# A change to a kernel

A Trainium2 kernel in raw Bass. Each change is traced through the code before it is run; then its result is given, and at the end why.

## The inputs

From the reference program:

~~~python
D_MODEL = 1024
BATCH = 1
SEQ = 512
DEPTH = 2
DEC_BATCH = 8
DEC_SEQ = 1
PAST_LEN = 4096
PAGE_SIZE = 128
MIX_WIDTH = D_MODEL
A_WIDTH = MIX_WIDTH // 2
B_WIDTH = MIX_WIDTH - A_WIDTH
HEAD_DIM = 128
A_HEADS = A_WIDTH // HEAD_DIM
B_HEADS = B_WIDTH // HEAD_DIM
CONV_W = 4
CHUNK = 64
ROPE_BASE = 10000.0
EPS = 1e-6
L2_EPS = 1e-6
FF_RAW = -(-8 * D_MODEL // 3)
D_FF = -(-FF_RAW // 256) * 256
IN_SIZES = (3 * A_WIDTH, A_WIDTH, A_HEADS, A_HEADS, B_WIDTH, B_WIDTH, B_WIDTH, B_WIDTH)
IN_WIDTH = sum(IN_SIZES)
kernel_name = "hybrid_gdn_retention_decoder_step"
_drawn_inputs = setup_inputs
def setup_inputs(seed: int = 0) -> dict:
    key = jax.random.key(seed)
    ks = jax.random.split(key, 20)
    f32 = jnp.float32
    nrm = lambda k, s, sc: jax.random.normal(k, s, f32) * sc
    return {
        "x_prompt": nrm(ks[0], (BATCH, SEQ, D_MODEL), 1.0),
        "x_sample": nrm(ks[1], (DEC_BATCH, DEC_SEQ, D_MODEL), 1.0),
        "state_conv": nrm(ks[2], (DEPTH, DEC_BATCH, CONV_W - 1, 3 * A_WIDTH), 1.0),
        "state_gdn": nrm(ks[3], (DEPTH, DEC_BATCH, A_HEADS, HEAD_DIM, HEAD_DIM), 0.5),
        "state_ret": nrm(ks[4], (DEPTH, DEC_BATCH, B_HEADS, HEAD_DIM, HEAD_DIM), 1.0),
        "w_in": nrm(ks[5], (DEPTH, D_MODEL, IN_WIDTH), D_MODEL ** -0.5),
        "conv_w": nrm(ks[6], (DEPTH, CONV_W, 3 * A_WIDTH), CONV_W ** -0.5),
        "a_log": jnp.log(jax.random.uniform(ks[7], (DEPTH, A_HEADS), f32, 1.0, 16.0)),
        "dt_bias": nrm(ks[8], (DEPTH, A_HEADS), 0.1),
        "gdn_norm_w": 1.0 + nrm(ks[9], (DEPTH, HEAD_DIM), 0.02),
        "ret_norm_w": 1.0 + nrm(ks[10], (DEPTH, HEAD_DIM), 0.02),
        "w_out": nrm(ks[11], (DEPTH, MIX_WIDTH, D_MODEL), MIX_WIDTH ** -0.5),
        "norm_mix_pre": 1.0 + nrm(ks[12], (DEPTH, D_MODEL), 0.02),
        "norm_mix_post": 1.0 + nrm(ks[13], (DEPTH, D_MODEL), 0.02),
        "norm_ffn_pre": 1.0 + nrm(ks[14], (DEPTH, D_MODEL), 0.02),
        "norm_ffn_post": 1.0 + nrm(ks[15], (DEPTH, D_MODEL), 0.02),
        "w_gate_up": nrm(ks[16], (DEPTH, D_MODEL, 2 * D_FF), D_MODEL ** -0.5),
        "w_down": nrm(ks[17], (DEPTH, D_FF, D_MODEL), D_FF ** -0.5),
    }
def setup_inputs(seed=0):
    import zlib
    import numpy as np
    out = dict(_drawn_inputs(seed))
    spreads = {}
    factors = {}
    for name, (base, spread) in spreads.items():
        noise = np.random.default_rng([zlib.crc32(name.encode()), seed]).standard_normal(out[name].shape)
        drawn = base * np.exp(spread * noise) if base else spread * noise
        out[name] = __import__('jax').numpy.asarray(drawn.astype(out[name].dtype))
    for name, factor in factors.items():
        out[name] = (out[name] * factor).astype(out[name].dtype)
    return out
~~~

## The kernel

This version passes the check below. Parts that the changes do not touch are left out, as marked.

~~~python
import math
import concourse.bass as bass
import numpy as np
from concourse import mybir
from contextlib import ExitStack
def trunk(nc, xT, w_slabs, w_ba, w_rows, dt_bias, a_log, conv_hist, state_gdn, state_ret, c_f32, c_rope,
          c_mask, yT, conv_tail, gdn_prompt, ret_prompt, gdn_sample, ret_sample, a_tmp, x_tmp):
    fp32 = mybir.dt.float32
    fp32r = mybir.dt.float32r
    bf16 = mybir.dt.bfloat16
    ALU = mybir.AluOpType
    ACT = mybir.ActivationFunctionType
    P = 128
    KT = 8
    H = 4
# ... lines 16 to 18 left out
    FT = 22
    DEPTH = w_slabs.shape[0]
    SLABS = w_slabs.shape[1]
    D = KT * P
# ... lines 23 to 26 left out
    HC = HALF + NBH
# ... lines 28 to 30 left out
    EPS = 1e-6
# ... lines 32 to 34 left out
    NS, NW = 2, 3
    S_OR, S_OG, S_GU, S_DN = 32, 36, 40, 84
    T_OR, T_OG, T_GU, T_DN, TILES = 32, 40, 48, 92, 100
    assert SLABS == S_DN + KT * FT // 8
    C_ID, C_ONE, C_LE, C_GT = 0, P, 2 * P, 3 * P
# ... lines 40 to 47 left out
    R_MPRE, R_MPOST, R_FPRE, R_FPOST = 0, KT, 2 * KT, 3 * KT
    R_CONV = 4 * KT
    R_GN = R_CONV + CW * QKV
    R_RN = R_GN + 1
    NR = R_RN + 1
# ... lines 53 to 57 left out
    with ctx:
# ... lines 59 to 62 left out
        hT = sb("hT", [P, KT, 2, HC])
# ... lines 64 to 66 left out
        Wh = sb("Wh", [P, NW, KT, P], fp32r)
        Wl = sb("Wl", [P, NW, KT, P], fp32r)
        Xh = sb("Xh", [P, KT, 2, HC], fp32r)
        wba = sb("wba", [P, DEPTH, KT, 2 * H])
        wb2 = sb("wb2", [P, KT, 4 * H], fp32r)
        prm = sb("prm", [P, DEPTH, NR])
        histT = sb("histT", [P, DEPTH, QKV, NB, CW - 1])
        rb = sb("rb", [P, 2, HC])
        sqb = sb("sqb", [P, 2, 2 * HC])
# ... lines 76 to 111 left out
        HF = 2 * HC
# ... lines 113 to 120 left out
        Xl = at("Xl", XL0, 0, [P, KT, 2, HC], fp32r)
        fT = at("fT", XL0, 0, [P, KT, 2, HC])
        rope = at("rope", RP0, 0, [P, 2, 2, HC])
        dst = at("dst", RP0, 0, [P, 2, 4, P])
        upd = at("upd", UP0, 0, [P, 2, HC])
        ss = at("ss", UP0, 0, [P, 2, HC])
# ... lines 127 to 167 left out
        S = at("S", A0, o, [P, H, P])
# ... lines 169 to 172 left out
        actH = at("actH", A0, 0, [P, FT, 2, HC], fp32r)
        actL = at("actL", A0, FT * HF, [P, FT, 2, HC], fp32r)
# ... lines 175 to 180 left out
        PS = ctx.enter_context(nc.psum_tensor("PS", [P, 8, 512], fp32))
        def bank4(i):
            return PS[:, i, :].rearrange("p (h n) -> p h n", h=H)
        def pj(slot):
            return PS[:, 2 * slot:2 * slot + 2, 0:HC]
        B_BA, B_G, B_ST, B_SD, B_DR, B_DG, B_QK, B_DN = 0, 64, 96, 128, 192, 224, 288, 352
        ident = cf[:, C_ID:C_ID + P]
        ones = cf[:, C_ONE:C_ONE + P]
# ... lines 189 to 191 left out
        sqh = sqb[:].rearrange("p s (a n) -> p s a n", a=2)
# ... lines 193 to 196 left out
        def mT(k):
            return mT0[:, k] if k < H else mT1[:, k - H]
# ... lines 199 to 204 left out
        def flat2(ap):
            return ap.rearrange("p a b -> p (a b)")
# ... lines 207 to 209 left out
            return i // 2, slice((i % 2) * P, (i % 2 + 1) * P)
        names = (
# ... lines 212 to 220 stand in the diff
            "k3_ready nrR_pre srf_ready gate_up "
            "hi_split sq_ready rb_ready xh_ready gate_exp eg_ready rk_ready oR_ready oRsq_ready gB_ready silu_done sqk_ready tap_ready kst_ready "
            "kt_ready stat_exp dk_ready nrR_ready gZ_ready wT_ready vn_ready osq_ready orms_ready cath_ready "
            "catRh_ready drms_ready dcath_ready gate_silu ah_ready f_ready "
            "x_zeroed mtk_ready kc_ready kd_ready s_decayed "
            "dve_step act_step pool_step").split()
        s = {n: sem(n) for n in names}
        class Steps:
# ... lines 229 to 234 left out
                self.n += 1
                ins.then_inc(self.own, 1)
# ... lines 237 to 242 stand in the diff
                last = 8 * (n - S_DN) + 7
                if (last + 1) % FT:
                    eng.wait_ge(s["slab_part"], l * 20 + (n - S_DN - (n - S_DN > 10)) + 1)
                    return
                t = T_DN + last // FT
            elif n >= S_GU:
                t = n - S_GU + T_GU
            elif n >= S_OR:
                t = T_OR + 2 * (n - S_OR) + 1
            else:
# ... lines 253 to 258 stand in the diff
                l, n = divmod(G, SLABS)
                if G >= NS:
                    sp.wait_ge(s["lo_split"], G - NS + 1)
                sp.dma_start(stage[:, G % NS], w_slabs[l, n].rearrange("p (k n) -> p k n", k=KT)).then_inc(s[f"slab{G % NS}_loaded"], 16)
            def x_part(i):
                sp.dma_start(hT[:, 2 * i:2 * i + 2], xT[:, 2 * i:2 * i + 2]).then_inc(s[f"x{i}_loaded"], 16)
            x_part(0)
            sp.dma_start(prm[:], w_rows).then_inc(s["row_loaded"], 16)
            slab(0)
            sp.dma_start(cf[:], c_f32).then_inc(s["const_loaded"], 16)
# ... lines 269 to 279 left out
            for l in range(DEPTH):
                for n in range(SLABS):
# ... lines 282 to 293 left out
                    if n == 28:
                        sp.wait_ge(s["xq_stored"], (l + 1) * 32)
                        sp.wait_ge(s["x_zeroed"], (l + 1) * 2)
                        for i, x in enumerate((Xinv, XT)):
                            for d in range(NBK):
                                r = slice(d * BL, (d + 1) * BL)
                                sp.dma_start(x[r, :, :, r].rearrange("p c h j -> p (c h) j"), x_tmp[l, i, :, d].rearrange("c r j -> r c j")).then_inc(s["x_loaded"], 16)
                    if n == 42:
                        sp.wait_ge(s["silu_done"], (l + 1) * QKV)
                        sp.dma_start(conv_tail[l], tailT[:]).then_inc(s["tail_stored"], 16)
                    if n == 44:
                        sp.wait_ge(s["s_ready"], (l + 1) * NC)
                        sp.dma_start(gdn_prompt[l], S[:]).then_inc(s["state_stored"], 16)
                        sp.wait_ge(s["srf_ready"], l + 1)
# ... lines 308 to 321 stand in the diff
                w = (u // 2 + H) % (2 * H) if reading else u // 2
                src = (state_gdn if w < H else state_ret)[l, w % H, :, 4 * (u % 2):4 * (u % 2) + 4, :]
                n = l * 16 + (u // 2) + (0 if reading else 8)
                pool.dma_start(dst[:, u % 2], src).then_inc(s[f"dst{u % 2}_loaded"], 16)
            def store_state(l, u):
                w = u // 2
                pool.wait_ge(s["dst_new"], l * 16 + u + 1)
                to = (gdn_sample if w < H else ret_sample)[l, w % H, :, 4 * (u % 2):4 * (u % 2) + 4, :]
                pool.dma_start(to, dst[:, u % 2]).then_inc(s[f"dst{u % 2}_stored"], 16)
# ... lines 331 to 389 left out
        def _(pe):
            mm, tr = nc.tensor.matmul, nc.tensor.transpose
            pe.wait_ge(s["const_loaded"], 32)
            def mm6(slot, ws, pos, xh, xl, first, last):
                for w, x in ((Wh, xh), (Wh, xl), (Wl, xh)):
# ... lines 395 to 428 stand in the diff
                        t, j = divmod(at_step[0], KT)
                        at_step[0] += 1
# ... lines 431 to 434 left out
                        if j == KT - 1:
                            ins.then_inc(s["tile_done"], 1)
                def out_tiles(i0, i1, s0, t0, k0):
                    for i in range(i0, i1):
                        if i % 2 == 0:
                            wait_slab(l, s0 + i // 2)
                        wait_tile(l, t0 + i)
                        for j in range(H):
                            ins = mm6(i % 2, (l * SLABS + s0 + i // 2) % NW, (i % 2) * H + j, Xh[:, k0 + j], Xl[:, k0 + j], j == 0, j == H - 1)
                        ins.then_inc(s["tile_done"], 1)
                def ret_a(c):
# ... lines 446 to 452 stand in the diff
                    cs = slice(c * P, (c + 1) * P)
                    for h in range(H):
# ... lines 455 to 459 left out
                    ins.then_inc(s["rtr_mm"], 1)
                def ret_b(c):
                    cs = slice(c * P, (c + 1) * P)
                    pe.wait_ge(s["rk_ready"], l * NC + c + 1)
# ... lines 464 to 578 left out
                def products(c):
# ... lines 580 to 587 left out
                        pe.wait_ge(s["decode_read"], l + 1)
                    cs = slice(c * P, (c + 1) * P)
# ... lines 590 to 596 stand in the diff
                        mm(PS[0:4 * H, 6 + a, 0:HC], wb2[:, j, :], Xh[:, j, a, :], start=j == 0, stop=False)
                        ins = mm(PS[0:2 * H, 6 + a, 0:HC], wb2[:, j, 0:2 * H], Xl[:, j, a, :], start=False, stop=j == KT - 1)
                ins.then_inc(s["ba_done"], 1)
                proj(3 * KT)
                pe.wait_ge(s["badiag_ready"], l + 1)
                for c in range(NC):
                    mm(PS[:, 7, B_BA + c * 2 * H:B_BA + (c + 1) * 2 * H], ba16[:, c // 2, (c % 2) * P:(c % 2 + 1) * P], cf[0:4 * H, C_E8:C_E8 + 2 * H], start=True, stop=True)
                mm(PS[:, 6, 0:NB * 2 * H], cf[0:4 * H, C_ONE:C_ONE + P], bad[:].rearrange("a b n -> a (b n)"), start=True, stop=True).then_inc(s["bad_done"], 1)
# ... lines 605 to 727 left out
                out_tiles(5, 7, S_OR, T_OR, H)
                pe.wait_ge(s["cat_done"], l * NC + NC - 1)
                out_rows(NC - 1)
# ... lines 731 to 746 stand in the diff
                        ins = tr(PS[0:3 * H * NB, 6, (2 * i + group) * P:(2 * i + group + 1) * P], flat2(kv[:, group]).bitcast(fp32), ident)
                ins.then_inc(s["row_T"], 1)
                for i in range(2, 2 * FT):
                    wait_slab(l, S_GU + i)
                    wait_tile(l, T_GU + i)
                    for j in range(KT):
                        ins = mm6(i % 2, (l * SLABS + S_GU + i) % NW, j, Xh[:, j], Xl[:, j], j == 0, j == KT - 1)
# ... lines 754 to 760 stand in the diff
                        if b % 8 == 0:
                            wait_slab(l, S_DN + b // 8)
                        if i == 0:
                            pe.wait_ge(s["act_ready"], l * FT + j + 1)
                        ins = mm6(i % 2, (l * SLABS + S_DN + b // 8) % NW, b % 8, actH[:, j], actL[:, j], j == 0, j == FT - 1)
                        if j == FT - 1:
# ... lines 767 to 773 stand in the diff
            step = Steps(act, s["act_step"])
            def exp_tables():
                nc.scalar.preload_act_table_set("natural_log_exp_and_others")
            def silu_tables():
                nc.scalar.preload_act_table_set("silu_and_others")
            def hi(G):
                if G < DEPTH * SLABS:
                    act.wait_ge(s[f"slab{G % NS}_loaded"], (G // NS + 1) * 16)
                    if G >= NW:
                        wait_free(act, G - NW)
# ... lines 784 to 827 stand in the diff
                def ret_rows(c):
                    act.wait_ge(s["rod_mm"], l * NC + c + 1)
                    A(oR[:, c], bank4(5), ACT.Copy).then_inc(s["oR_ready"], 1)
                    act.wait_ge(s["oR_ready"], l * NC + c + 1)
                    for h in range(H):
                        ins = A(dump[:, h, :], oR[:, c, h, :], ACT.Square, accum_out=nrR[:, 0, c * H + h:c * H + h + 1])
                    ins.then_inc(s["oRsq_ready"], 1)
                def first_tap(j):
                    u, row = j % 2, R_CONV + conv_row(j)
                    act.wait_ge(s["raw_ready"], l * QKV + j + 1)
                    if j >= 2:
                        act.wait_ge(s["silu_done"], l * QKV + j - 1)
                    A(conv[:, u], raw[:, u, 0:CONV_N], ACT.Copy, scale=prm[:, l, row:row + 1]).then_inc(s["tap_ready"], 1)
                def silu_tile(j):
# ... lines 842 to 845 left out
                    to = (kT, vT, qT)[j // H][:, j % H, :]
# ... lines 847 to 967 left out
                dec_h = Xh[:, 0:H].rearrange("p k a n -> p (k a) n")[:, :, HALF:HC]
                A(dec_h, gatesZ[:].rearrange("p h a n -> p (h a) n")[:, :, HALF:HC], ACT.Copy).then_inc(s["dcath_ready"], 1)
# ... lines 970 to 986 stand in the diff
                    act.wait_ge(s["tile_free0"], (T0 + T_GU + 2 * j) // 2 + 1)
                    A(gp[:], gp[:], ACT.Silu).then_inc(s["gate_silu"], 1)
                    hi(G0 + S_GU + 2 * j + 1 + NW)
# ... lines 990 to 1002 stand in the diff
            step = Steps(dve, s["dve_step"])
            def sig(ins, name, count):
                ins.then_inc(s[name], 1)
                dve.wait_ge(s[name], count)
            def lo(G):
                if G < DEPTH * SLABS:
                    dve.wait_ge(s["hi_split"], G + 1)
                    V.tensor_tensor(Wl[:, G % NW], stage[:, G % NS], Wh[:, G % NW].bitcast(fp32), ALU.subtract).then_inc(s["lo_split"], 1)
            for l in range(DEPTH):
                G0, T0 = l * SLABS, l * TILES
                def done(t):
                    dve.wait_ge(s["tile_done"], T0 + t + 1)
                def freed(ins, t):
# ... lines 1016 to 1034 stand in the diff
                    dve.wait_ge(s["ba_loaded"], 16)
                    dve.wait_ge(s["const_loaded"], 32)
# ... lines 1037 to 1043 stand in the diff
                    if r:
                        sig(ins, "rope_scaled", l + 1)
# ... lines 1046 to 1068 left out
                def conv_tile(t, between=None):
                    j, u = (t - 12 if t < 16 else t - 16), t % 2
                    row = R_CONV + conv_row(j)
# ... lines 1072 to 1079 left out
                    sig(V.tensor_copy(win[:, :, 0:CW - 1], histT[:, l, j]), "raw_ready", l * QKV + j + 1)
# ... lines 1081 to 1190 left out
                        V.scalar_tensor_tensor(gs[:], ga[:, :, H:2 * H], -1.0, ga[:, :, H:2 * H], ALU.mult, ALU.max).then_inc(s["gate_pre"], 1)
# ... lines 1192 to 1340 left out
                lo(G0 + S_OR + NW + 2)
                gate_cat(NC - 1)
                out_half(6)
                rest_cat(NC - 1)
# ... lines 1345 to 1363 stand in the diff
                    cols = C_E3 + (u // 2 % H) * NB + (u % 2) * 4
                    n = 3 * H * NB
                    V.tensor_tensor(vblks[u % 2], vrows[:, u // 8, :].unsqueeze(1).to_broadcast([n, 4, P]), cf[0:n, cols:cols + 4].unsqueeze(2).to_broadcast([n, 4, P]), ALU.mult).then_inc(s["vblk_ready"], 1)
                def new_state(u):
# ... lines 1368 to 1370 left out
                    to = dst[:, half]
                    if w < H:
                        for i in range(4):
                            b = 4 * half + i
                            ins = V.scalar_tensor_tensor(to[:, i, :], to[:, i, :], adec[:, b, w:w + 1], PS[:, 4 + half, i * P:(i + 1) * P], ALU.mult, ALU.add)
# ... lines 1376 to 1382 stand in the diff
                    dve.wait_ge(s["act_a"], l * FT + j)
                    freed(V.tensor_tensor(gp[:], pj(0), rb[:], ALU.mult), t)
                    lo(G0 + S_GU + 2 * j + NW)
# ... lines 1386 to 1392 left out
                    dve.wait_ge(s["act_ready"], l * FT + j)
                    freed(V.tensor_tensor(up[:], pj(1), rb[:], ALU.mult), t + 1)
                    evacuated(t + 1)
                    dve.wait_ge(s["gate_silu"], l * FT + j + 1)
# ... lines 1397 to 1400 left out
                    if 1 <= j < 16:
                        value_block(j)
# ... lines 1403 to 1422 stand in the diff
    gamma = 1.0 - 2.0 ** (-5.0 - np.arange(heads))
# ... lines 1424 to 1434 left out
    pos = np.concatenate([tok[:seq // 2], new, tok[seq // 2:], new])
# ... lines 1436 to 1448 left out
    H, out = heads, []
# ... lines 1450 to 1455 left out
        for k0 in (H, 0):
# ... lines 1457 to 1466 left out
def kernel(**inputs):
# ... lines 1468 to 1472 left out
    def add(name, a):
        arrays[name] = np.ascontiguousarray(a)
        args.append(nc.dram_tensor(name, a.shape, mybir.dt.from_np(a.dtype), kind="ExternalInput").ap())
    ins = {n: np.asarray(a) for n, a in inputs.items()}
# ... lines 1477 to 1479 left out
    P, H, kt, half = dim, heads, d // dim, seq // 2
# ... lines 1481 to 1506 left out
        args.append(nc.dram_tensor(name, shape, mybir.dt.float32, kind="Internal").ap())
# ... lines 1508 to 1522 left out
~~~

## The check

Each version is built for the chip and then run in the instruction-level simulator with its race detector on. The run must end, and the outputs must be finite and agree with the reference within bounds. A version can fail by a data race, a semaphore race, a deadlock, NaN or inf, wrong values, a read of memory that it has not written, or a refusal by the build. The simulator fills memory that was never written with NaN and refuses most reads of bytes that still belong to an earlier tile.

## Change 1, to the kernel above

~~~diff
--- before.py
+++ after.py
@@ -212,9 +212,9 @@
             "const_loaded row_loaded ba_loaded hist_loaded adt_loaded rope_loaded rope_reloaded x0_loaded x1_loaded x2_loaded "
             "x3_loaded slab0_loaded slab1_loaded dst0_loaded dst1_loaded dst0_stored dst1_stored tail_stored "
             "state_stored y_stored a_stored a_loaded xq_stored x_loaded "
-            "tile_done slab_part x_sums norm_sum ba_done bad_done gst_done rtr_mm rod_mm v_T k_T st_mm sd_mm "
+            "tile_done half_done slab_part x_sums norm_sum ba_done bad_done gst_done rtr_mm rod_mm v_T k_T st_mm sd_mm "
             "dr_mm dec_mm aT_T kq_mm tO_T y_mm x_mm w_mm vn_mm qs_mm ds_mm o_mm oT_T dsum_mm row_T outer_mm kk_mm "
-            "tile_free0 tile_free1 lo_split h_ready x_ready sq_added wba_ready raw_ready rope_scaled badiag_ready gate_pre "
+            "tile_free0 tile_free1 half_free lo_split h_ready x_ready sq_added wba_ready raw_ready rope_scaled badiag_ready gate_pre "
             "g_ready conv_done rv_ready rs_ready bv_ready dkin_ready prod_ready mt_ready a_ready xq_ready pt_ready onR_ready "
             "catR_done catDR_ready catD_ready dsq_ready dcat_ready decode_read y_ready x_new s_ready o_ready osum_ready "
             "on_ready cat_done catX_ready catRX_ready m_ready rows_ready vblk_ready dst_new act_a act_ready c1_ready "
@@ -237,6 +237,21 @@
             def need(self):
                 if self.n:
                     self.eng.wait_ge(self.own, self.n)
+        HN = 2 * KT
+        SPLIT = KT - 2 + 1
+        def nth(l, n, k, a):
+            if n == 3 or n == 0 and l == 0 or n == 1 and k < 2:
+                return 2 * k + a + 1
+            if n == 1:
+                return 4 + a * (KT - 2) + k - 1
+            return a * KT + k + 1
+        def nth_added(n, k, a):
+            if n == 1 and k >= 2:
+                return 4 + a * (KT - 3) + k - 1
+            return 2 * k + a + 1
+        def nth_norm(l, n):
+            return (l * 2 + n // 2) * HN
+        ADDED = HN - 2
         def wait_free(eng, G):
             l, n = divmod(G, SLABS)
             if n >= S_DN:
@@ -253,6 +268,7 @@
                 t = n
             eng.wait_ge(s["tile_done"], l * TILES + t + 1)
         block = ctx.enter_context(nc.Block())
+        Y_PARTS = [(0, 0, 4), (0, 4, 8), (1, 0, 3), (1, 3, 6), (1, 6, 8)]
         @block.sync
         def _(sp):
             def slab(G):
@@ -308,14 +324,14 @@
                         sp.dma_start(ret_prompt[l], Sr[:]).then_inc(s["state_stored"], 16)
                     if l * SLABS + n >= 2:
                         slab(l * SLABS + n)
-            for k in range(KT):
-                sp.wait_ge(s["h_ready"], (DEPTH - 1) * 2 * KT + KT + k + 1)
-                sp.dma_start(yT[:, k], hT[:, k]).then_inc(s["y_stored"], 16)
+            for a, k0, k1 in Y_PARTS:
+                sp.wait_ge(s["h_ready"], nth_norm(DEPTH - 1, 3) + a * KT + k1)
+                sp.dma_start(yT[:, k0:k1, a], hT[:, k0:k1, a]).then_inc(s["y_stored"], 16)
             sp.wait_ge(s["tail_stored"], DEPTH * 16)
             sp.wait_ge(s["state_stored"], DEPTH * 32)
             for a in range(2):
                 sp.wait_ge(s[f"dst{a}_stored"], 16 * DEPTH * 8)
-            sp.wait_ge(s["y_stored"], 16 * KT)
+            sp.wait_ge(s["y_stored"], 16 * len(Y_PARTS))
         @block.gpsimd
         def _(pool):
             def load_state(l, u, reading):
@@ -395,34 +411,58 @@
                     for a in range(2):
                         ins = mm(PS[:, 2 * slot + a, 0:HC], w[:, ws, pos, :], x[:, a, :], start=first and w is Wh and x is xh, stop=last and w is Wl)
                 return ins
+            def mm3(slot, a, ws, pos, xh, xl, first, last):
+                for w, x in ((Wh, xh), (Wh, xl), (Wl, xh)):
+                    ins = mm(PS[:, 2 * slot + a, 0:HC], w[:, ws, pos, :], x[:, a, :], start=first and w is Wh and x is xh, stop=last and w is Wl)
+                return ins
             def wait_tile(l, t):
                 T_ = l * TILES + t
                 if T_ >= 2:
                     pe.wait_ge(s[f"tile_free{t % 2}"], T_ // 2)
             def wait_slab(l, n):
                 pe.wait_ge(s["lo_split"], l * SLABS + n + 1)
-            def add_sums(l, n, k):
-                pe.wait_ge(s["sq_ready"], (l * 4 + n) * KT + k + 1)
-                for a in range(2):
-                    ins = mm(PS[:, 4 + a, 0:HC], ones, sqh[:, k % 2, a, :], start=k == 0, stop=k == KT - 1)
-                ins.then_inc(s["x_sums"], 1)
-            def norm_sum(l, n):
-                pe.wait_ge(s["sq_added"], (l * 2 + n // 2 + 1) * KT)
-                for a in range(2):
-                    ins = mm(PS[:, 4 + a, 0:HC], ones, ss[:, a, :], start=True, stop=True)
-                ins.then_inc(s["norm_sum"], 1)
+            def add_sums(l, n, k, a):
+                pe.wait_ge(s["sq_ready"], (l * 4 + n) * HN + nth(l, n, k, a))
+                mm(PS[:, 4 + a, 0:HC], ones, sqh[:, k % 2, a, :], start=k == 0, stop=k == KT - 1).then_inc(s["x_sums"], 1)
+            def norm_sum(l, n, a):
+                pe.wait_ge(s["sq_added"], (l * 2 + n // 2) * ADDED + nth_added(n, KT - 2, a))
+                mm(PS[:, 4 + a, 0:HC], ones, ss[:, a, :], start=True, stop=False)
+                pe.wait_ge(s["sq_ready"], (l * 4 + n) * HN + nth(l, n, KT - 1, a))
+                mm(PS[:, 4 + a, 0:HC], ones, sqh[:, 1, a, :], start=False, stop=True).then_inc(s["norm_sum"], 1)
             for l in range(DEPTH):
-                def first_two(n, n0, t0):
+                def first_two():
                     for u in range(2):
-                        wait_slab(l, n0 + u)
-                        wait_tile(l, t0 + u)
+                        wait_slab(l, u)
                     for k in range(KT):
-                        pe.wait_ge(s["x_ready"], l * 2 * KT + (KT if n else 0) + k + 1)
+                        pe.wait_ge(s["x_ready"], 2 * k + 2)
                         for u in range(2):
-                            ins = mm6(u, (l * SLABS + n0 + u) % NW, k, Xh[:, k], Xl[:, k], k == 0, k == KT - 1)
+                            ins = mm6(u, u, k, Xh[:, k], Xl[:, k], k == 0, k == KT - 1)
                             if k == KT - 1:
                                 ins.then_inc(s["tile_done"], 1)
-                        add_sums(l, n, k)
+                        for a in range(2):
+                            add_sums(l, 0, k, a)
+                def first_halves(n, n0, t0):
+                    for a in range(2):
+                        for k in range(KT):
+                            pe.wait_ge(s["x_ready"], nth_norm(l, n) + nth(l, n, k, a))
+                            if k:
+                                add_sums(l, n, k, a)
+                            for u in range(2):
+                                if k == 0 and a == 0:
+                                    wait_slab(l, n0 + u)
+                                    if n == 0 and u == 0:
+                                        wait_tile(l, t0)
+                                    else:
+                                        pe.wait_ge(s["half_free"], l * SPLIT + (SPLIT - 2 + u if n else 0))
+                                if k == 0 and a == 1:
+                                    wait_tile(l, t0 + u)
+                                ins = mm3(u, a, (l * SLABS + n0 + u) % NW, k, Xh[:, k], Xl[:, k], k == 0, k == KT - 1)
+                                if k == KT - 1 and a == 1:
+                                    ins.then_inc(s["tile_done"], 1)
+                            if k == 0:
+                                add_sums(l, n, k, a)
+                            if a == 0 and k == 3:
+                                norm_sum(l if n else l - 1, 1 if n else 3, 1)
                 at_step = [2 * KT]
                 def proj(steps):
                     for _ in range(steps):
@@ -446,7 +486,7 @@
                     if c == 0:
                         for a in range(2):
                             pe.wait_ge(s[f"tile_free{a}"], l * TILES // 2 + 6)
-                        pe.wait_ge(s["rb_ready"], l * 4 + 1)
+                        pe.wait_ge(s["rb_ready"], (l * 4 + 1) * 2)
                     else:
                         pe.wait_ge(s["rs_ready"], l * NC + c)
                         pe.wait_ge(s["oR_ready"], l * NC + c)
@@ -590,7 +630,10 @@
                     for h in range(H):
                         ins = mm(PS[:, 4 + c, h * P:(h + 1) * P], kT[:, h, cs], qT[:, h, cs], start=True, stop=True)
                     ins.then_inc(s["kq_mm"], 1)
-                first_two(0, 0, 0)
+                if l == 0:
+                    first_two()
+                else:
+                    first_halves(0, 0, 0)
                 pe.wait_ge(s["wba_ready"], l + 1)
                 for a in range(2):
                     for j in range(KT):
@@ -731,16 +774,28 @@
                 out_tiles(7, 8, S_OR, T_OR, H)
                 pe.wait_ge(s["catX_ready"], (l + 1) * NC)
                 pe.wait_ge(s["dcat_ready"], l + 1)
-                out_tiles(0, KT, S_OG, T_OG, 0)
-                norm_sum(l, 1)
+                out_tiles(0, 2, S_OG, T_OG, 0)
+                for a in range(2):
+                    for i in range(2, KT):
+                        if a == 0 and i % 2 == 0:
+                            wait_slab(l, S_OG + i // 2)
+                        if a == 0 and i >= 4:
+                            pe.wait_ge(s["half_free"], l * SPLIT + i - 3)
+                        else:
+                            wait_tile(l, T_OG + i)
+                        for j in range(H):
+                            ins = mm3(i % 2, a, (l * SLABS + S_OG + i // 2) % NW, (i % 2) * H + j, Xh[:, j], Xl[:, j], j == 0, j == H - 1)
+                        ins.then_inc(s["tile_done" if a else "half_done"], 1)
+                        if a and i == 3:
+                            norm_sum(l, 1, 0)
                 def outer(u):
                     pe.wait_ge(s["vblk_ready"], l * 16 + u + 1)
                     if u >= 2:
                         pe.wait_ge(s["dst_new"], l * 16 + u - 1)
                     elif u == 0:
-                        pe.wait_ge(s["rb_ready"], l * 4 + 3)
+                        pe.wait_ge(s["rb_ready"], (l * 4 + 3) * 2)
                     mm(PS[:, 4 + u % 2, :], krows[:, u // 8, :], vblks[u % 2].rearrange("p a n -> p (a n)"), start=True, stop=True).then_inc(s["outer_mm"], 1)
-                first_two(2, S_GU, T_GU)
+                first_halves(2, S_GU, T_GU)
                 pe.wait_ge(s["k3_ready"], l + 1)
                 for i, kv in enumerate((k3, v3)):
                     for group in range(2):
@@ -754,7 +809,7 @@
                     ins.then_inc(s["tile_done"], 1)
                     if i >= 4 and i % 2 == 0 and i < 36:
                         outer((i - 4) // 2)
-                for i in range(KT):
+                for i in range(KT - 1):
                     wait_tile(l, T_DN + i)
                     for j in range(FT):
                         b = i * FT + j
@@ -767,7 +822,24 @@
                             ins.then_inc(s["tile_done"], 1)
                         elif b % 8 == 7:
                             ins.then_inc(s["slab_part"], 1)
-                norm_sum(l, 3)
+                i = KT - 1
+                wait_tile(l, T_DN + i)
+                for a in range(2):
+                    for j in range(FT):
+                        b = i * FT + j
+                        if a == 0 and b % 8 == 0:
+                            wait_slab(l, S_DN + b // 8)
+                        ins = mm3(i % 2, a, (l * SLABS + S_DN + b // 8) % NW, b % 8, actH[:, j], actL[:, j], j == 0, j == FT - 1)
+                        if a == 0 and j == FT - 1:
+                            ins.then_inc(s["half_done"], 1)
+                        elif a and j == FT - 1:
+                            ins.then_inc(s["tile_done"], 1)
+                        elif a and b % 8 == 7:
+                            ins.then_inc(s["slab_part"], 1)
+                        if a and j == 7:
+                            norm_sum(l, 3, 0)
+                if l + 1 == DEPTH:
+                    norm_sum(l, 3, 1)
         @block.scalar
         def _(act):
             A = nc.scalar.activation
@@ -784,44 +856,54 @@
                     A(Wh[:, G % NW], stage[:, G % NS], ACT.Copy).then_inc(s["hi_split"], 1)
             for l in range(DEPTH):
                 G0, T0 = l * SLABS, l * TILES
-                def square(n, k, src):
+                def square(n, k, src, a=None, l=l):
+                    h = 0 if a is None else a
                     if n % 2 == 0:
                         if k >= 2:
-                            act.wait_ge(s["x_sums"], l * 2 * KT + (n // 2) * KT + k - 1)
-                        else:
-                            act.wait_ge(s["sq_added"], l * 2 * KT + (n // 2) * KT)
+                            act.wait_ge(s["x_sums"], nth_norm(l, n) + nth(l, n, k - 2, 1 if a is None else a))
+                        elif l or n:
+                            m, o = (l, 1) if n else (l - 1, 3)
+                            if k == 0:
+                                act.wait_ge(s["sq_added"], (m * 2 + o // 2) * ADDED + nth_added(o, KT - 2, h))
+                            else:
+                                act.wait_ge(s["norm_sum"], (m * 2 + o // 2) * 2 + h + 1)
                     else:
                         if k >= 2:
-                            act.wait_ge(s["sq_added"], (l * 2 + n // 2) * KT + k - 1)
+                            act.wait_ge(s["sq_added"], (l * 2 + n // 2) * ADDED + nth_added(n, k - 2, 1 if a is None else a))
                         elif n == 1:
                             act.wait_ge(s["st_mm"], (l + 1) * 2 * H)
                         else:
-                            act.wait_ge(s["x_sums"], (l + 1) * 2 * KT)
-                    A(sqh[:, k % 2], src, ACT.Square).then_inc(s["sq_ready"], 1)
-                def root_mean(n):
+                            act.wait_ge(s["x_sums"], nth_norm(l, n) + HN)
+                    to = sqh[:, k % 2] if a is None else sqh[:, k % 2, a]
+                    A(to, src, ACT.Square).then_inc(s["sq_ready"], 2 if a is None else 1)
+                def root_mean(n, a, l=l):
+                    T0 = l * TILES
                     if n % 2 == 0:
-                        act.wait_ge(s["x_sums"], l * 2 * KT + (n // 2) * KT + KT)
-                    else:
-                        act.wait_ge(s["norm_sum"], l * 2 + n // 2 + 1)
-                        for a in range(2):
-                            act.wait_ge(s[f"tile_free{a}"], (T0 + (32 if n == 1 else T_DN)) // 2)
-                    step(A(rb[:], PS[:, 4:6, 0:HC], ACT.Ln, scale=1.0 / D, bias=EPS))
-                    A(rb[:], rb[:], ACT.Exp, scale=-0.5).then_inc(s["rb_ready"], 1)
-                exp_tables()
-                for k in range(KT):
-                    if l == 0:
-                        if k == 0:
-                            act.wait_ge(s["row_loaded"], 16)
+                        act.wait_ge(s["x_sums"], nth_norm(l, n) + nth(l, n, KT - 1, a))
+                    else:
+                        act.wait_ge(s["norm_sum"], (l * 2 + n // 2) * 2 + a + 1)
+                        for u in range(2):
+                            act.wait_ge(s[f"tile_free{u}"], (T0 + (32 if n == 1 else T_DN)) // 2)
+                    step(A(rb[:, a], PS[:, 4 + a, 0:HC], ACT.Ln, scale=1.0 / D, bias=EPS))
+                    A(rb[:, a], rb[:, a], ACT.Exp, scale=-0.5).then_inc(s["rb_ready"], 1)
+                def round_x(n, k, a, l=l):
+                    act.wait_ge(s["h_ready"], nth_norm(l, n) - HN + a * KT + k + 1)
+                    if n == 0 and k == 0 and a == 0:
+                        act.wait_ge(s["tile_done"], (l - 1) * TILES + T_DN)
+                    row = (R_FPRE if n else R_MPRE) + k
+                    A(Xh[:, k, a], hT[:, k, a], ACT.Copy, scale=prm[:, l, row:row + 1]).then_inc(s["xh_ready"], 1)
+                    square(n, k, hT[:, k, a], a, l)
+                if l == 0:
+                    exp_tables()
+                    act.wait_ge(s["row_loaded"], 16)
+                    for k in range(KT):
                         act.wait_ge(s[f"x{k // 2}_loaded"], 16)
-                    else:
-                        act.wait_ge(s["h_ready"], l * 2 * KT - KT + k + 1)
-                    if l and k == 0:
-                        act.wait_ge(s["tile_done"], T0 - TILES + T_DN)
-                    A(Xh[:, k], hT[:, k], ACT.Copy, scale=prm[:, l, R_MPRE + k:R_MPRE + k + 1]).then_inc(s["xh_ready"], 1)
-                    square(0, k, hT[:, k])
-                    if l == 0 and k < 3:
-                        hi(k)
-                root_mean(0)
+                        A(Xh[:, k], hT[:, k], ACT.Copy, scale=prm[:, l, R_MPRE + k:R_MPRE + k + 1]).then_inc(s["xh_ready"], 2)
+                        square(0, k, hT[:, k])
+                        if k < 3:
+                            hi(k)
+                    root_mean(0, 0)
+                    root_mean(0, 1)
                 def ret_copy(c):
                     act.wait_ge(s["rtr_mm"], l * NC + c + 1)
                     A(T[:, 0], bank4(4), ACT.Copy).then_inc(s["rk_ready"], 1)
@@ -970,17 +1052,40 @@
                 hi(G0 + S_OR + NW + 2)
                 round_cat(NC - 1)
                 hi(G0 + S_OR + NW + 3)
+                for k in range(2):
+                    if k:
+                        hi(G0 + S_OG + NW)
+                    act.wait_ge(s[f"tile_free{k}"], (T0 + T_OG + k) // 2 + 1)
+                    square(1, k, mT(k))
+                for k in range(2, KT):
+                    act.wait_ge(s["half_free"], l * SPLIT + k - 1)
+                    square(1, k, mT(k)[:, 0], 0)
+                def square_out(k):
+                    act.wait_ge(s[f"tile_free{k % 2}"], (T0 + T_OG + k) // 2 + 1)
+                    square(1, k, mT(k)[:, 1], 1)
+                square_out(2)
+                square_out(3)
+                root_mean(1, 0)
+                hi(G0 + S_OG + NW + 1)
+                square_out(4)
+                round_x(2, 0, 0)
+                square_out(5)
+                hi(G0 + S_OG + NW + 2)
+                round_x(2, 1, 0)
+                square_out(6)
+                round_x(2, 2, 0)
+                square_out(7)
+                hi(G0 + S_OG + NW + 3)
+                for k in range(3, 5):
+                    round_x(2, k, 0)
+                root_mean(1, 1)
+                for k in range(5, KT):
+                    round_x(2, k, 0)
                 for k in range(KT):
-                    if k % 2:
-                        hi(G0 + S_OG + NW + k // 2)
-                    act.wait_ge(s[f"tile_free{k % 2}"], (T0 + T_OG + k) // 2 + 1)
-                    square(1, k, mT(k))
-                root_mean(1)
-                for k in range(KT):
-                    act.wait_ge(s["h_ready"], l * 2 * KT + k + 1)
-                    A(Xh[:, k], hT[:, k], ACT.Copy, scale=prm[:, l, R_FPRE + k:R_FPRE + k + 1]).then_inc(s["xh_ready"], 1)
-                    square(2, k, hT[:, k])
-                root_mean(2)
+                    round_x(2, k, 1)
+                    if k == 3:
+                        root_mean(2, 0)
+                root_mean(2, 1)
                 silu_tables()
                 for j in range(FT):
                     hi(G0 + S_GU + 2 * j + NW)
@@ -990,13 +1095,43 @@
                     act.wait_ge(s["act_a"], l * FT + j + 1)
                     A(actH[:, j], up[:], ACT.Copy).then_inc(s["ah_ready"], 1)
                 exp_tables()
-                for i in range(KT * FT // 8):
+                def square_down(k):
+                    act.wait_ge(s[f"tile_free{k % 2}"], (T0 + T_DN + k) // 2 + 1)
+                    if k < KT - 1:
+                        square(3, k, fT[:, k])
+                    else:
+                        square(3, k, fT[:, k, 1], 1)
+                for i in range(KT * FT // 8 - NW):
                     hi(G0 + S_DN + i + NW)
+                    for k in range(KT - 2):
+                        if (FT * k + FT - 1) // 8 == i:
+                            square_down(k)
+                square_down(KT - 2)
+                act.wait_ge(s["half_free"], (l + 1) * SPLIT)
+                square(3, KT - 1, fT[:, KT - 1, 0], 0)
+                if l + 1 < DEPTH:
+                    hi(G0 + SLABS)
+                    root_mean(3, 0)
+                    round_x(0, 0, 0, l + 1)
+                    hi(G0 + SLABS + 1)
+                    round_x(0, 1, 0, l + 1)
+                    round_x(0, 2, 0, l + 1)
+                    square_down(KT - 1)
+                    hi(G0 + SLABS + 2)
+                    for k in range(3, 5):
+                        round_x(0, k, 0, l + 1)
+                    root_mean(3, 1)
+                    for k in range(5, KT):
+                        round_x(0, k, 0, l + 1)
                     for k in range(KT):
-                        if (FT * k + FT - 1) // 8 == i:
-                            act.wait_ge(s[f"tile_free{k % 2}"], (T0 + T_DN + k) // 2 + 1)
-                            square(3, k, fT[:, k])
-                root_mean(3)
+                        round_x(0, k, 1, l + 1)
+                        if k == 3:
+                            root_mean(0, 0, l + 1)
+                    root_mean(0, 1, l + 1)
+                else:
+                    root_mean(3, 0)
+                    square_down(KT - 1)
+                    root_mean(3, 1)
         @block.vector
         def _(dve):
             V = nc.vector
@@ -1016,19 +1151,29 @@
                     ins.then_inc(s[f"tile_free{t % 2}"], 1)
                 def evacuated(t):
                     dve.wait_ge(s[f"tile_free{t % 2}"], (T0 + t) // 2 + 1)
-                def rest_x(n, k, row, layer=l):
-                    count = layer * 2 * KT + (KT if n else 0) + k + 1
-                    dve.wait_ge(s["xh_ready"], count)
-                    V.scalar_tensor_tensor(Xl[:, k], hT[:, k], prm[:, layer, row + k:row + k + 1], Xh[:, k].bitcast(fp32), ALU.mult, ALU.subtract).then_inc(s["x_ready"], 1)
-                def add_squares(n, k):
-                    dve.wait_ge(s["sq_ready"], (l * 4 + n) * KT + k + 1)
-                    sig(V.tensor_tensor(flat2(ss[:]), flat2(ss[:]), sqb[:, k % 2], ALU.add), "sq_added", (l * 2 + n // 2) * KT + k + 1)
-                def new_h(n, k, src, row):
-                    step(V.scalar_tensor_tensor(upd[:], src, prm[:, l, row + k:row + k + 1], rb[:], ALU.mult, ALU.mult))
-                    sig(V.tensor_tensor(hT[:, k], hT[:, k], upd[:], ALU.add), "h_ready", l * 2 * KT + (n // 2) * KT + k + 1)
+                def rest_x(n, k, a, layer=l):
+                    row = (R_FPRE if n else R_MPRE) + k
+                    dve.wait_ge(s["xh_ready"], nth_norm(layer, n) + nth(layer, n, k, a))
+                    V.scalar_tensor_tensor(Xl[:, k, a], hT[:, k, a], prm[:, layer, row:row + 1], Xh[:, k, a].bitcast(fp32), ALU.mult, ALU.subtract).then_inc(s["x_ready"], 1)
+                def add_squares(n, k, a=None):
+                    b = 1 if a is None else a
+                    dve.wait_ge(s["sq_ready"], (l * 4 + n) * HN + nth(l, n, k, b))
+                    if a is None:
+                        ins = V.tensor_tensor(flat2(ss[:]), flat2(ss[:]), sqb[:, k % 2], ALU.add)
+                    else:
+                        ins = V.tensor_tensor(ss[:, a], ss[:, a], sqh[:, k % 2, a], ALU.add)
+                    ins.then_inc(s["sq_added"], 2 if a is None else 1)
+                    dve.wait_ge(s["sq_added"], (l * 2 + n // 2) * ADDED + nth_added(n, k, b))
+                def new_h(n, k, a, src):
+                    row = (R_FPOST if n == 3 else R_MPOST) + k
+                    if k == 0:
+                        dve.wait_ge(s["rb_ready"], (l * 4 + n) * 2 + a + 1)
+                    step(V.scalar_tensor_tensor(upd[:, a], src, prm[:, l, row:row + 1], rb[:, a], ALU.mult, ALU.mult))
+                    sig(V.tensor_tensor(hT[:, k, a], hT[:, k, a], upd[:, a], ALU.add), "h_ready", nth_norm(l, n) + a * KT + k + 1)
                 if l == 0:
                     for k in range(KT):
-                        rest_x(0, k, R_MPRE)
+                        dve.wait_ge(s["xh_ready"], 2 * k + 2)
+                        V.scalar_tensor_tensor(Xl[:, k], hT[:, k], prm[:, l, R_MPRE + k:R_MPRE + k + 1], Xh[:, k].bitcast(fp32), ALU.mult, ALU.subtract).then_inc(s["x_ready"], 2)
                         if k < 3:
                             lo(k)
                 if l == 0:
@@ -1037,7 +1182,7 @@
                     dve.wait_ge(s["hist_loaded"], 16)
                 step(V.tensor_copy(wb2[:, :, 0:2 * H], wba[:, l]))
                 V.tensor_tensor(wb2[:, :, 2 * H:4 * H], wba[:, l], wb2[:, :, 0:2 * H].bitcast(fp32), ALU.subtract).then_inc(s["wba_ready"], 1)
-                dve.wait_ge(s["rb_ready"], l * 4 + 1)
+                dve.wait_ge(s["rb_ready"], (l * 4 + 1) * 2)
                 dve.wait_ge(s["rope_reloaded" if l else "rope_loaded"], 16)
                 for r in range(2):
                     ins = V.tensor_tensor(rope[:, r], rope[:, r], rb[:], ALU.mult)
@@ -1345,19 +1490,41 @@
                 out_half(7)
                 lo(G0 + S_OR + NW + 3)
                 step(V.memset(ss[:], 0.0))
-                for k in range(KT):
+                for k in range(2):
                     done(T_OG + k)
                     evacuated(T_OR + k)
-                    freed(V.tensor_tensor(mT(k), mT(k), pj(k % 2), ALU.add), T_OG + k)
-                    if k % 2:
-                        lo(G0 + S_OG + NW + k // 2)
+                    freed(V.tensor_tensor(mT(k), mT(k), pj(k), ALU.add), T_OG + k)
+                    if k:
+                        lo(G0 + S_OG + NW)
                     add_squares(1, k)
-                dve.wait_ge(s["rb_ready"], l * 4 + 2)
+                for k in range(2, KT):
+                    dve.wait_ge(s["half_done"], l * SPLIT + k - 1)
+                    evacuated(T_OR + k)
+                    V.tensor_tensor(mT(k)[:, 0], mT(k)[:, 0], PS[:, 2 * (k % 2), 0:HC], ALU.add).then_inc(s["half_free"], 1)
+                    if k < KT - 1:
+                        add_squares(1, k, 0)
+                def second_half(k):
+                    done(T_OG + k)
+                    freed(V.tensor_tensor(mT(k)[:, 1], mT(k)[:, 1], PS[:, 2 * (k % 2) + 1, 0:HC], ALU.add), T_OG + k)
+                    if k < KT - 1:
+                        add_squares(1, k, 1)
+                second_half(2)
+                second_half(3)
+                lo(G0 + S_OG + NW + 1)
                 for k in range(KT):
-                    new_h(1, k, mT(k), R_MPOST)
+                    new_h(1, k, 0, mT(k)[:, 0])
                     if k:
-                        rest_x(2, k - 1, R_FPRE)
-                rest_x(2, KT - 1, R_FPRE)
+                        rest_x(2, k - 1, 0)
+                    if k < 4:
+                        second_half(k + 4)
+                        if k % 2:
+                            lo(G0 + S_OG + NW + 2 + k // 2)
+                rest_x(2, KT - 1, 0)
+                for k in range(KT):
+                    new_h(1, k, 1, mT(k)[:, 1])
+                    if k:
+                        rest_x(2, k - 1, 1)
+                rest_x(2, KT - 1, 1)
                 def value_block(u):
                     if u >= 2:
                         dve.wait_ge(s["outer_mm"], l * 16 + u - 1)
@@ -1376,7 +1543,7 @@
                     else:
                         ins = V.scalar_tensor_tensor(to.rearrange("p b e -> p (b e)"), to.rearrange("p b e -> p (b e)"), cf[:, C_GS + w - H:C_GS + w - H + 1], PS[:, 4 + half, :], ALU.mult, ALU.add)
                     ins.then_inc(s["dst_new"], 1)
-                dve.wait_ge(s["rb_ready"], l * 4 + 3)
+                dve.wait_ge(s["rb_ready"], (l * 4 + 3) * 2)
                 for j in range(FT):
                     t = T_GU + 2 * j
                     done(t)
@@ -1403,20 +1570,40 @@
                     dve.wait_ge(s["ah_ready"], l * FT + j + 1)
                     V.tensor_tensor(actL[:, j], up[:], actH[:, j].bitcast(fp32), ALU.subtract).then_inc(s["act_ready"], 1)
                 step(V.memset(ss[:], 0.0))
-                for i in range(KT * FT // 8):
+                def down_tile(k):
+                    done(T_DN + k)
+                    freed(V.tensor_copy(fT[:, k], pj(k % 2)), T_DN + k)
+                    add_squares(3, k)
+                for i in range(KT * FT // 8 - NW):
                     lo(G0 + S_DN + i + NW)
-                    for k in range(KT):
+                    for k in range(KT - 2):
                         if (FT * k + FT - 1) // 8 == i:
-                            done(T_DN + k)
-                            freed(V.tensor_copy(fT[:, k], pj(k % 2)), T_DN + k)
-                            add_squares(3, k)
-                dve.wait_ge(s["rb_ready"], l * 4 + 4)
+                            down_tile(k)
+                down_tile(KT - 2)
+                dve.wait_ge(s["half_done"], (l + 1) * SPLIT)
+                V.tensor_copy(fT[:, KT - 1, 0], PS[:, 2, 0:HC]).then_inc(s["half_free"], 1)
+                dve.wait_ge(s["half_free"], (l + 1) * SPLIT)
+                lo(G0 + SLABS)
                 for k in range(KT):
-                    new_h(3, k, fT[:, k], R_FPOST)
+                    new_h(3, k, 0, fT[:, k, 0])
                     if k and l + 1 < DEPTH:
-                        rest_x(0, k - 1, R_MPRE, l + 1)
+                        rest_x(0, k - 1, 0, l + 1)
+                    if k == 1:
+                        lo(G0 + SLABS + 1)
+                    if k == 3:
+                        done(T_DN + KT - 1)
+                        freed(V.tensor_copy(fT[:, KT - 1, 1], PS[:, 3, 0:HC]), T_DN + KT - 1)
+                    if k == 4:
+                        lo(G0 + SLABS + 2)
                 if l + 1 < DEPTH:
-                    rest_x(0, KT - 1, R_MPRE, l + 1)
+                    rest_x(0, KT - 1, 0, l + 1)
+                evacuated(T_DN + KT - 1)
+                for k in range(KT):
+                    new_h(3, k, 1, fT[:, k, 1])
+                    if k and l + 1 < DEPTH:
+                        rest_x(0, k - 1, 1, l + 1)
+                if l + 1 < DEPTH:
+                    rest_x(0, KT - 1, 1, l + 1)
 def _constants(nc_, heads, seq, nb, past_len=4096, rope_base=10000.0):
     P = 128
     i = np.arange(P)
~~~

### Trace

1. The diff, in order.
- Names: adds `half_done` (from PE) and `half_free` (from DVE).
- Helpers: `nth`, `nth_added`, `nth_norm`, with HN=16, SPLIT=7, ADDED=14.
- SP: the yT stores are cut into five parts by half `a`, with `y_stored` waited at 16*5.
- PE: adds `mm3`, per-half `add_sums` and `norm_sum` (banks 4+a), and `first_halves`. Output tiles 2..7 and the last down tile run half by half.
- ACT: per-half `square`, `root_mean` and `round_x`, with the squares of norm 1 interleaved with `round_x(2, ...)`.
- DVE: per-half `rest_x`, `add_squares`, `new_h`, `second_half`, and a split of the last down tile.
- `rb_ready` waits are doubled.

2. SP stores. `h_ready` rises 16 per norm. `nth_norm(DEPTH-1,3)` is (1*2+1)*16=48. Part (0,0,4) waits 52, and part (1,6,8) waits 48+8+8=64, the last. `new_h` runs all k for a=0, then a=1, so each count covers its slices. The five parts cover every k for both halves, giving 80 in `y_stored`. Closed.

3. `half_free` and `half_done`. DVE raises `half_free` for k=2..7, giving l*7+1..6, then once for the last down tile, giving l*7+7. PE at i=4, a=0 waits l*7+1, which is k=2, the previous user of bank 0. At i=7 it waits l*7+4, which is k=5, bank 2. `first_halves(2)` waits l*7+5 for u=0 (k=6) and l*7+6 for u=1 (k=7). For layer 1, norm 0, u=1 waits 7, the down half. The u=0 `wait_tile(1,0)` asks `tile_free0` >= 50, which includes tile 98. Halves a=1 wait for whole tiles: `wait_tile(l,48)` needs l*50+24, tile 46 included. The projection banks are guarded.

4. Could the weight slots block the halved out tiles? Tiles 2..7 use slabs S_OG+1..3. Slab S_OG+3 is `G0+S_OG+NW`. Its `hi` frees on tile T_OG+1, and both `hi` and `lo` for it are issued before the first halves are finished. The next slab, S_OG+NW+1, waits for T_OG+3, which PE reaches in its a=1 pass. No cycle appears here.

5. `rb` by halves. Could `root_mean(2,0)` overwrite `rb[:,0]` while `new_h(1,*,0)` reads it? It follows `round_x(2,3,1)`, whose `h_ready` wait is for a=1, k=3, past every a=0 update. `root_mean(2,1)` follows `round_x(2,7,1)`. Both are ordered.

6. Statistic banks. Bank 4 is read by `root_mean(1,0)`. It is written again by `add_sums(l,2,0,0)`, which waits `sq_ready` at relative 17, counting from (l*4+1)*16. On ACT this count comes after the Ln and its step. Bank 5 gets `norm_sum(l,1,1)` after `add_sums` of k=3, a=0. Whether each `sq_ready` count means the square it names needs the actual ACT order.

7. Run ACT for norm 1 in layer 0, counts relative to 16. `square(1,0)` and `square(1,1)` have a=None and add 2 each: 4. The a=0 squares of k=2..7 give 5..10. `square_out(2)` gives 11 and `square_out(3)` 12. `square_out(4)` gives 13. Next comes `round_x(2, 0, 0)`, whose last line is `square(n, k, hT[:, k, a], a, l)`, and that ends in `.then_inc(s["sq_ready"], 2 if a is None else 1)`: 14. Then `square_out(5)` gives 15, `round_x(2,1,0)` 16, `square_out(6)` 17, `round_x(2,2,0)` 18, `square_out(7)` 19, `round_x(2,3,0)` 20.

8. Now the DVE reader. `nth(l,1,k,1)` is 4+6+k-1: k=4 gives 13, k=5 gives 14, k=6 gives 15. `add_squares(1,4,1)` at 13 matches `square_out(4)`. `add_squares(1,5,1)` waits for 14, which is met by `round_x(2,0,0)`. The square of k=5 is the 15th increment. `add_squares(1,6,1)` waits for 15, while k=6 is the 17th.

9. Does another wait order `square_out(5)` before that read? DVE at loop k=1 does `new_h(1,1,0)`, then `rest_x(2,0,0)`, which waits `xh_ready` of `round_x(2,0,0)`, before `square_out(5)` in ACT's order. Then `second_half(5)` waits `done(45)`, adds, raises `tile_free1`, and enters `add_squares`. ACT's `square_out(5)` waits for that very `tile_free1`. So the k=5 square starts only after the DVE release, while the DVE read needs only the 14. ACT writes `sqh[:,1,1]`, and DVE reads `sqh[:,1,1]` with no path from write to read. ACT's own wait, `nth_added(1,3,1)`=11, concerns the k=3 reader. The pair is unordered. The k=6 pair on `sqh[:,0,1]` has the same form: its preceding `rest_x(2,1,0)` reaches only `round_x(2,1,0)`, before `square_out(6)`.

10. Effect on values: when the read wins, it adds the stale squares of k=3 in place of k=5 in `ss[:,1]`, so the mean for half 1 is also wrong. The stale bytes are written and finite.

11. Do the PE readers suffer too? `norm_sum(l,1,0)` wants 10, before the interleave. `norm_sum(l,1,1)` wants 16, but stands after `add_sums(2,3,0)`, which wants 20, and by then `square_out(7)` (19) has fired. `add_sums` of k=0,1,2 want 17,18,19, with their squares at 14,16,18. At the layer turn, norm 3's last half is likewise the 19th, and its `norm_sum` follows a wait for 20. These counts are late enough; the DVE ones are not.

12. Would a hang come first? ACT `round_x(2,2,0)` needs `x_sums` 1, whose PE wait of 17 is met by `square_out(6)` just before. `square_out(4)` needs `sq_added` 10, from DVE's `second_half(2)`. `round_x(2,0,0)` needs `sq_added` 9, the a=0 sum through k=6, already added. Nothing blocks on the way to step 9. All `sq_ready` increments come from ACT in queue order, so the counting itself is deterministic: the wait just names the wrong square.

13. Forecast: the certain fault is DVE's read of `sqh[:,1,1]` in `add_squares(1,5,1)` in layer 0, unordered with ACT's `square_out(5)`, with k=6 next. The race detector should report it before the wrong numbers can be compared. The bank handling and `half_free` counts look sound.

Verdict before the run: it fails with a data race (chance of passing: 4 in 100).

### Result

The version failed with a data race.

~~~text
RaceCondition: Single-core race (core 0)
WRITE(sqb) without proper synchronization with prior op READ(sqb) which is DVE instruction #417, but this WRITE is only synchronized with DVE instructions through #416.
Prior Instruction I-16106 : DVE TensorTensor wait:S[sq_ready]>=30 out=[dt.float32@ss_54_set+260:[[520, 128], [1, 260]]] in=[dt.float32@ss_54_set+260:[[520, 128], [1, 260]], dt.float32@sqb_set+780:[[1040, 128], [1, 260]]] op=AluOpType.add  update:S[sq_added]++1
Current Instruction I-13938 : ACT Activation wait:S[sq_added]>=11 out=[dt.float32@sqb_set+780:[[1040, 128], [1, 260]]] in=[dt.float32@mT1_60_set+780:[[2080, 128], [1, 260]], 0, 1, 0] func=ActivationFunctionType.Square  update:S[sq_ready]++1
~~~

## Trying a fix

Steps 7 to 9 found this: DVE #417, waiting `sq_ready`>=30, is `add_squares(1,5,1)`; the ACT write at `sqb`+780 is `square_out(5)`, increment 31. `nth` must count interleaved rounds: 15, 17, 19 for k=5, 6, 7. Mending it there also corrects `norm_sum(l,1,1)` and keeps the interleave.

~~~diff
--- before.py
+++ after.py
@@ -244,5 +244,5 @@
                 return 2 * k + a + 1
             if n == 1:
-                return 4 + a * (KT - 2) + k - 1
+                return 4 + a * (KT - 2) + k - 1 + a * max(k - 4, 0)
             return a * KT + k + 1
         def nth_added(n, k, a):
~~~

DVE then reads each square after its own increment, and ACT's existing `sq_added` waits of 11 to 13 order every rewrite of `sqh` behind its reader. The later counts could close a cycle, but `square_out(5)` and `square_out(6)` need only tiles that `second_half` frees before it waits, and `norm_sum` already stands behind 20. Only norm 1 counts change. A fault in a left-out line or at the layer turn may still show. Chance of passing: 84 in 100.

The patched version passed the check.

The pass confirms the new counts: the race is gone and no cycle closed; it was not run on a chip. The patch cures the fault and gives up no printed overlap. "every rewrite" is false: `square_out(4)` waits for 10, and the rounds use other waits. "need only tiles" is false: `square_out(5)` also waits for `sq_added` 11. At the layer turn `nth` still gives 16 where the square is 19th; the earlier wait for 20 covers it.

## Why change 1 failed

The rule is from the code and the message: a count on a shared semaphore names a write only if the increments come in the order that the count assumes. Before the change ACT issued all squares of one norm before the next norm's, so the counts matched.

A chip would be harmed. The Trainium skill's architecture page says engines run in parallel and synchronise only by semaphores, so the add can take k=3's stale squares (not run).

The trace in hindsight. The forecast was right. Steps 7 to 9 decided it, and they hold.

The second fault that step 9 named, k=6 on `sqh[:,0,1]`, recounts as a wait of 15 against the 17th increment. The message does not name it, and the patched version lacks it, since its wait there is 17.

The patched version keeps the waits and `half_free` counts of steps 3 to 5, which supports them in the simulator. It also keeps step 6's wait of 17 in `add_sums(l,2,0,0)`, met by `square_out(6)`, which comes after `root_mean(1,0)` on ACT.

To carry over. When a change interleaves two sequences of instructions that raise one semaphore on one engine, list the increments in that engine's program order and compare each waited count with the write it is meant to name.
